# A change to a kernel

A Trainium2 kernel in raw Bass. Each change is traced through the code before it is run; then its result is given, and at the end why.

## The inputs

From the reference program:

~~~python
D_MODEL = 1024
BATCH = 1
SEQ = 256
DEPTH = 2
BRANCH_WIDTH = D_MODEL // 2
N_BRANCH = 3
POOL_WINDOWS = (2, 4, 8, 16)
POOL_GROUPS = len(POOL_WINDOWS)
POOL_WIDTH = BRANCH_WIDTH
POOL_GROUP_DIM = POOL_WIDTH // POOL_GROUPS
DA_HEAD_DIM = 64
DA_WIDTH = BRANCH_WIDTH
DA_HEADS = DA_WIDTH // (2 * DA_HEAD_DIM)
Q_BLOCK = 128
REL_BUCKETS = 32
REL_MAX_DIST = 128
RW_WIDTH = BRANCH_WIDTH
RW_HEAD_DIM = 64
RW_HEADS = RW_WIDTH // RW_HEAD_DIM
DECAY_RANK = 64
ICLR_RANK = 64
GATE_RANK = 128
RW_LOW = 2 * DECAY_RANK + 2 * ICLR_RANK + GATE_RANK
RW_SHIFT_WIDTH = 3 * RW_WIDTH + RW_LOW
RW_SPLITS = [RW_WIDTH, 2 * RW_WIDTH, 3 * RW_WIDTH,
             3 * RW_WIDTH + 2 * DECAY_RANK, 3 * RW_WIDTH + 2 * DECAY_RANK + 2 * ICLR_RANK]
GN_EPS = 64e-5
IN_SPLITS = [POOL_WIDTH, POOL_WIDTH + DA_WIDTH, POOL_WIDTH + 2 * DA_WIDTH,
             POOL_WIDTH + 3 * DA_WIDTH, POOL_WIDTH + 3 * DA_WIDTH + RW_SHIFT_WIDTH]
D_FF = 4 * D_MODEL
LN_EPS = 1e-5
GRID_W = 64
def setup_inputs(seed=0):
    out = dict(first_inputs(seed))
    for name, value in second_inputs(seed + 1).items():
        if name != "x":
            out[name + "_2"] = value
    return out
def setup_inputs(seed=0):
    import zlib
    import numpy as np
    out = dict(_drawn_inputs(seed))
    spreads = {}
    factors = {'ln0_b': 3.689,
     'pool_scale': 8.0,
     'da_lambda': 3.172,
     'da_subln_g': 8.0,
     'rw_w2': 8.0,
     'rw_a0': 8.0,
     'rw_k_k': 8.0,
     'rw_k_a': 8.0,
     'rw_r_k': 2.945,
     'rw_gn_g': 8.0,
     'rw_gn_b': 27.86,
     'b_gate': 8.0,
     'ln1_b': 3.308,
     'ln2_b': 3.36,
     'ada_b_2': 3.361,
     'norm_mix_g_2': 2.691,
     'attn_sinks_2': 64.0,
     'ssm_conv_b_2': 24.165,
     'ssm_D_2': 129.488,
     'ssm_norm_g_2': 3.747,
     'norm_ffn_g_2': 2.74}
    for name, (base, spread) in spreads.items():
        noise = np.random.default_rng([zlib.crc32(name.encode()), seed]).standard_normal(out[name].shape)
        drawn = base * np.exp(spread * noise) if base else spread * noise
        out[name] = __import__('jax').numpy.asarray(drawn.astype(out[name].dtype))
    for name, factor in factors.items():
        out[name] = (out[name] * factor).astype(out[name].dtype)
    return out
~~~

## The kernel

This version passes the check below. Parts that the changes do not touch are left out, as marked.

~~~python
from contextlib import ExitStack
import math
import numpy as np
import concourse.bass as bass
import concourse.mybir as mybir
F32 = mybir.dt.float32
ALU = mybir.AluOpType
ACT = mybir.ActivationFunctionType
AX = mybir.AxisListType
P = 128
T = 256
NT = T // P
D = 1024
KT = D // P
DEPTH = 2
# ... lines 16 to 29 left out
NBANK = 8
HB = 64
C_ID, C_ONE, C_BON, C_MSK, C_LVL, C_SCN, C_POOL, C_IDC, C_SEL = 0, 128, 256, 384, 896, 1664, 2176, 4224, 4288
# ... lines 33 to 45 left out
DI = 2 * D
NG = 8
SH = 32
O_XS, O_B, O_C, O_DT = DI, 2 * DI, 2 * DI + D, 2 * DI + 2 * D
CONV = list(range(16, 32)) + list(range(16))
# ... lines 51 to 58 stand in the diff
    with ExitStack() as ctx:
        MEM = ctx.enter_context(nc.sbuf_tensor("MEM", [P, 53200], F32))
        PS = ctx.enter_context(nc.psum_tensor("PS", [P, NBANK, 512], F32))
        sems = {}
        def S(name):
            if name not in sems:
                sems[name] = ctx.enter_context(nc.semaphore(name))
            return sems[name]
        cursor = [0]
        def mem(*shape, at=None):
            n = int(np.prod(shape))
            if at is None:
                at = cursor[0]
                cursor[0] += n
            assert at + n <= 53200, (at, n)
            ap = MEM[:, at:at + n]
            if len(shape) == 2:
                ap = ap.rearrange("p (a b) -> p a b", b=shape[1])
            elif len(shape) == 3:
                ap = ap.rearrange("p (a b c) -> p a b c", b=shape[1], c=shape[2])
            elif len(shape) == 4:
                ap = ap.rearrange("p (a b c d) -> p a b c d", b=shape[1], c=shape[2], d=shape[3])
            elif len(shape) == 5:
                ap = ap.rearrange("p (a b c d e) -> p a b c d e", b=shape[1], c=shape[2], d=shape[3], e=shape[4])
            return ap
        RING = mem(NSLOT, SLAB)
        CST = mem(5248)
        XTOK = mem(NT, D)
        XT = mem(KT, T)
        SM = mem(400)
        PV2 = mem(NPV2)
        PV = mem(DEPTH, NPV)
# ... lines 91 to 104 left out
        part = cursor[0]
# ... lines 106 to 142 left out
        R2B = R2A + 2048 + 400 + NPV2
# ... lines 144 to 147 left out
        GR = mem(2, D, at=R1 + 1664)
# ... lines 149 to 209 left out
        GSC = SM2[:, 8:24].rearrange("p (t n) -> p t n", t=2)
# ... lines 211 to 219 left out
        ident = CST[:, C_ID:C_ID + P]
# ... lines 221 to 233 left out
        MXN = SM[:, 80:96].rearrange("p (s n) -> p s n", n=2)
# ... lines 235 to 239 left out
        MOD = SM[:, 161:353].rearrange("p (l t n) -> p l t n", l=2, t=2)
# ... lines 241 to 247 stand in the diff
        DLT = mem(DEPTH, 2, 64, at=part + 4096 + 2048 + 512)
# ... lines 249 to 253 left out
        def filled(eng, by, key):
            n, who, rv = prods[key]
            assert who == by, key
            eaten[by] += 1
            assert eaten[by] == rv, ("consumed out of order", key, eaten[by], rv)
            eng.wait_ge(S("bank_filled"), n + 1)
            return PS[:, n % NBANK, :]
        def peek(eng, key):
            n, who, rv = prods[key]
            eng.wait_ge(S("bank_filled"), n + 1)
            return PS[:, n % NBANK, :]
# ... lines 265 to 267 left out
        def emptied(eng, key):
            n, who, rv = prods[key]
            eng.wait_ge(S("bank_read_by_" + who), rv)
# ... lines 271 to 274 left out
        tiled_at = {(1, 0): 1, (1, 1): 2, (1, 2): 3, (1, 3): 4, (2, 2): 5, (2, 3): 5, (2, 0): 6, (2, 1): 6, (3, 0): 7, (3, 1): 8, (4, 0): 9, (4, 1): 10}
# ... lines 276 to 279 left out
        NARROW = [(half, max(0, k0), 4 if k0 > 0 else 2) for half in range(2) for k0 in range(-2, NF2, 4)]
# ... lines 281 to 284 left out
        SEVENS = [(0, "qk", s) for s in (4, 0, 1, 2, 3)] + [(l, kind, s) for l in range(2) for s in range(NF2 // 2) for kind in ("fg", "fu") if s or kind == "fu"]
# ... lines 286 to 291 left out
        def _(pe):
            def take(key, by):
                n = len(hist)
                if n >= NBANK:
                    _, who, rv = prods[hist[n - NBANK]]
                    pe.wait_ge(S("bank_read_by_" + who), rv)
                n_read[by] += 1
                hist.append(key)
                assert key not in prods, key
                prods[key] = (n, by, n_read[by])
                return PS[:, n % NBANK, :]
            def done(ins):
                ins.then_inc(S("bank_filled"), 1)
# ... lines 305 to 376 left out
            def turn_normed(n, which=None):
                for t in which or STREAMS[n]:
                    pe.wait_ge(S("rms_normed"), normed_before[n] + NT * (STREAMS[n].index(t) + 1))
                    for c in range(4):
                        bank = take(("nT", n, t, c), ("act", "dve")[c % 2])
                        for k in range(2):
                            for q in range(NT):
                                ins = pe.transpose(bank[:, k * T + q * P:k * T + (q + 1) * P], XN[:, NT * t + q, (2 * c + k) * P:(2 * c + k + 1) * P], ident)
# ... lines 385 to 389 left out
            def ada_slab():
# ... lines 391 to 394 left out
                slabs.append([io["ada_w"][l].rearrange("(k p) n -> p k n", p=P)[:, 4 * (c % 2):4 * (c % 2) + 4, 512 * (c // 2):512 * (c // 2) + 512], 4, 512, ("ada_summed", i + 1)])
            def ada_products(n):
# ... lines 397 to 403 stand in the diff
                    o, k = place[r], (i - first) // 2
# ... lines 405 to 407 left out
            def ada_turned(n):
                first = n_turned[0]
                n_turned[0] += n
# ... lines 411 to 417 stand in the diff
            def turn_normed_tile(n, t, banks):
                pe.wait_ge(S("rms_normed"), normed_before[3] + t + 1)
                for half, bank in enumerate(banks):
                    for k in range(4):
                        kk = 4 * half + k
                        ins = pe.transpose(bank[:, k * P:(k + 1) * P], XN[:, t, kk * P:(kk + 1) * P], ident)
# ... lines 424 to 426 left out
            def turn_tile(n, t, banks):
                pe.wait_ge(S("ln_tile_done"), NT * n + t + 1)
                for half, bank in enumerate(banks):
# ... lines 430 to 446 left out
            for l in range(DEPTH):
# ... lines 448 to 802 left out
                wide(w_down[l], lambda k, t: HID[:, k, t * P:(t + 1) * P], DFF // P, lambda h, t: ("dn", l, h, t), between=True, by_token=True,
                     midway=(lambda: turn_normed(0, (1,))) if l == DEPTH - 1 else None, turn=n0 + 2 if l < DEPTH - 1 else None)
                ada_turned(ADA_DOWN + ADA_UP)
# ... lines 806 to 820 stand in the diff
                    m = min(P, cols - c * P)
# ... lines 822 to 826 left out
            def seven_products(w, c0, l, kind, s):
                n = len(seven_at)
                assert SEVENS[n] == (l, kind, s)
# ... lines 830 to 892 left out
            def down_narrow(w):
# ... lines 894 to 896 left out
                for half in range(2):
                    mine = [i for i in range(len(NARROW)) if NARROW[i][0] == half]
                    for group in [[i] for i in mine[:-2]] + [mine[-2:]]:
                        last = len(group) == 2
                        Ws = {}
                        for i in group:
                            _, k0, n = NARROW[i]
# ... lines 904 to 934 left out
                        else:
# ... lines 936 to 942 stand in the diff
                    for k in range(KT):
# ... lines 944 to 946 left out
                    emptied(pe, ("nq", 0, half))
# ... lines 948 to 958 stand in the diff
                    done(part(c, 1))
                close_slab()
# ... lines 961 to 967 stand in the diff
                    gate_by_tile(l)
                for i in FFN7[l]:
                    _, kind, s = SEVENS[i]
                    seven_products(io["ffn_gate" if kind == "fg" else "ffn_up"][l], 256 * s, l, kind, s)
# ... lines 972 to 975 left out
            W = a_slab(io["w_qkv"], QD + 256)
            emptied(pe, ("nT", 0, 1, 2))
# ... lines 978 to 984 stand in the diff
                    ins = pe.matmul(bank[:, 0:256], XT2[:, k, t * P:(t + 1) * P], W[:, k, :], start=k == 0, stop=k == KT - 1)
# ... lines 986 to 994 left out
            for i in QK7:
                seven_products(io["w_qkv"], 256 * SEVENS[i][2], 0, "qk", SEVENS[i][2])
# ... lines 997 to 999 left out
            def logits2(h):
# ... lines 1001 to 1005 left out
                for q in range(NT):
                    rows = slice(64 * q, 64 * q + 64)
# ... lines 1008 to 1048 left out
            for half in range(2):
                Ws = [b_slab(io["w_o"], 4 * j, 512 * half) for j in range(2)]
# ... lines 1051 to 1056 left out
                    done(ins)
# ... lines 1058 to 1064 stand in the diff
            def turn_conv(i):
                pe.wait_ge(S("conv_done"), CONV.index(i) + 1)
                bank = take(("ct", i), "dve")
                for n, t in enumerate(range(4) if i < 16 else (2, 3)):
                    ins = pe.transpose(bank[:, n * P:(n + 1) * P], XS[:, i % 4, t * P:(t + 1) * P], ident)
# ... lines 1070 to 1153 left out
        def _(act):
# ... lines 1155 to 1159 left out
            act.dma_start(PV2[:, :], io["pv2"]).then_inc(S("pv2_loaded"), 16)
            act.wait_ge(S("exponent_set"), 1)
            act.activation(SM[:, 369:370], EXPO, ACT.Identity)
            def copy(key, out, view=lambda b: b, func=ACT.Copy, **kw):
                b = filled(act, "act", key)
                act.activation(out, view(b), func, **kw).then_inc(S("bank_read_by_act"), 1)
            def turned(n, t):
                b = filled(act, "act", ("xT", n, t, 0))
                l, v = n // 2, V_LN + 16 * (n % 2)
                for k in range(4):
                    ins = act.activation(XT[:, k, t * P:(t + 1) * P], b[:, k * P:(k + 1) * P], ACT.Identity,
                                         bias=PV[:, l, v + 8 + k:v + 9 + k], scale=PV[:, l, v + k:v + k + 1])
# ... lines 1172 to 1176 left out
            def squares2(n, tiles=None):
                for t in tiles or RMS_TILES[n]:
                    if n:
                        act.wait_ge(S("x_tiled"), tiled_at[n, t])
                    elif t < NT:
                        act.wait_ge(S("ln_tile_done"), NT * 2 * DEPTH + t + 1)
# ... lines 1183 to 1192 stand in the diff
                for t in which or STREAMS[n]:
                    for c in (0, 2):
                        b = filled(act, "act", ("nT", n, t, c))
                        for k in range(2):
                            kk = 2 * c + k
                            ins = act.activation(XT2[:, kk, t * T:(t + 1) * T], b[:, k * T:(k + 1) * T], ACT.Identity,
                                                 bias=MODF[:, l, t, sh, kk:kk + 1], scale=GSC[:, t, kk:kk + 1])
                        ins.then_inc(S("bank_read_by_act"), 1)
            def modulated_tile(t):
                act.wait_ge(S("gains_ready"), 4)
                b = filled(act, "act", ("nq", t, 0))
                for kk in range(4):
                    ins = act.activation(XT2[:, kk, t * P:(t + 1) * P], b[:, kk * P:(kk + 1) * P], ACT.Identity,
                                         bias=MODF[:, 1, 0, 3, kk:kk + 1], scale=GSC[:, 0, kk:kk + 1])
                ins.then_inc(S("bank_read_by_act"), 1)
            for l in range(DEPTH):
                act.wait_ge(S("const_loaded"), 32)
                for t in range(NT):
                    turned(2 * l, t)
                    if t:
                        copy(("u", l, 1, 0), UTK[:, 0, 256:512], lambda b: b[:, 0:256])
                    if l == 0 and t == 0:
                        copy("bvec", BV[0:NH1, 0:512], lambda b: b[0:NH1, 0:512])
                        emptied(act, "bvec")
                        act.dma_start(io["bias_dram"], BV[0:NH1, 0:512]).then_inc(S("bias_stored"), 16)
# ... lines 1218 to 1228 stand in the diff
                    act.wait_ge(S("pv2_loaded"), 16)
                    act.activation(SC[:, :, :].rearrange("p k t -> p (k t)"), PV2[:, W_C:W_C + 16], ACT.Silu).then_inc(S("c_silu"), 1)
                for h in range(NH1):
                    copy(("q", l, h), QT[:, h, :], lambda b: b[:, 0:T], scale=0.125)
                for h in (1, 3):
                    copy(("k", l, h), KTT[:, h, :], lambda b: b[:, 0:T])
                for s in range(2):
                    for t in range(NT):
                        copy(("v", l, s, t), VA[:, t, 256 * s:256 * s + 256], lambda b: b[:, 0:256])
# ... lines 1238 to 1246 left out
                def exps(h):
                    for m in range(2):
                        act.wait_ge(S("logit_max"), 2 * (NH1 * l + h) + m + 1)
                        for q in range(NT):
                            act.activation(PR[:, 2 * (h % 2) + m, q, :], PR[:, 2 * (h % 2) + m, q, :], ACT.Exp,
                                           bias=MXN[:, 2 * h + m, q:q + 1],
# ... lines 1253 to 1327 left out
                for pair in range(4):
# ... lines 1329 to 1347 left out
                    for g in gs:
                        o = HB * (g % 2)
                        copy(("XO", l, g), AB[g % 2][o:o + HB, :, HB - o:2 * HB - o],
                             lambda b: b[o:o + HB, 0:256].rearrange("p (i n) -> p i n", i=4), scale=-1.0)
                    fill(extra[3])
                    for g in gs:
                        copy(("sa", l, g), flat(SA[g % 2][:, :, :]), lambda b: b[:, 0:256])
# ... lines 1355 to 1358 left out
                for t in range(NT):
# ... lines 1360 to 1366 stand in the diff
                    act.dma_start(SIN[:, :], io["sin"]).then_inc(S("const2_loaded"), 16)
# ... lines 1368 to 1380 stand in the diff
                act.wait_ge(S("seven_part"), 3 * i + 1)
                if i >= 2:
                    emptied(act, SEVENS[i - 2][:2] + ("a",) + SEVENS[i - 2][2:])
                act.activation(E1[:, i % 2, 0:tn], bank_of((l, kind, "a", s))[:, 0:tn], ACT.Copy).then_inc(S("p1_copied"), 1)
            def feed_forward_sevens(l):
                n = 2 * l + 1
                tn = P if l else T
                if l == 0:
# ... lines 1389 to 1395 stand in the diff
                        squares2(n, (t,))
# ... lines 1397 to 1403 stand in the diff
                for i in FFN7[l]:
                    _, kind, s = SEVENS[i]
                    if i < FFN7[l][-1]:
                        p1(i + 1)
                    if kind == "fg":
# ... lines 1409 to 1411 left out
                for half in range(2):
                    if l == 0:
                        if half:
                            emptied(act, ("p2", 0))
                        copy(("p1", half), D1[:, :, :].rearrange("p a n -> p (a n)"))
                    else:
                        if half:
                            emptied(act, ("n", 4, 0))
                        copy(("n", 0, half), N1, lambda b: b[:, 0:T])
# ... lines 1421 to 1430 stand in the diff
                    for g in range(NKV):
# ... lines 1432 to 1445 left out
            def exps2(h):
# ... lines 1447 to 1454 left out
                act.activation(ES2[:, h % 2, :], NM2[:, h % 2, :], ACT.Exp, bias=PV2[:, W_SK + h:W_SK + h + 1]).then_inc(S("p_exp"), 1)
# ... lines 1456 to 1459 left out
            for i in range(NHQ + 4):
# ... lines 1461 to 1469 left out
                if 2 <= i < NHQ + 2:
                    h = i - 2
                    for j in range(2):
                        if j == 0 and h >= 3:
                            peek(act, ("o2", h - 3))
                        copy(("px", h, j), PXTS[h % 3][:, 2 * j:2 * j + 2, :].rearrange("p a b -> p (a b)"))
# ... lines 1476 to 1482 stand in the diff
                    act.wait_ge(S("conv_summed"), p - 1)
# ... lines 1484 to 1505 left out
            act.activation(EXA[0:64, :], PV2[0:64, W_AL:W_AL + 1], ACT.Exp).then_inc(S("dt_step"), 1)
# ... lines 1507 to 1510 left out
            act.activation(WS[0:64, :], WS[0:64, :], ACT.Ln, bias=1.0).then_inc(S("dt_step"), 1)
            act.wait_ge(S("cum_ready"), 1)
            act.activation(WS[0:64, 0:T], CUM[0:64, T:2 * T], ACT.Exp, scale=-1.0, bias=TOT[0:64, :]).then_inc(S("dt_step"), 1)
# ... lines 1514 to 1593 left out
        def _(dve):
# ... lines 1595 to 1599 left out
            def read(ins):
                ins.then_inc(S("bank_read_by_dve"), 1)
# ... lines 1602 to 1624 left out
            def gains(n):
# ... lines 1626 to 1629 left out
                ins.then_inc(S("gains_ready"), 1)
                dve.wait_ge(S("gains_ready"), n + 1)
            def mean_square(n, t):
# ... lines 1633 to 1635 left out
                dve.tensor_scalar(MS2[:, t:t + 1], MS2[:, t:t + 1], 1.0 / D, EPS2, ALU.mult, ALU.add).then_inc(S("pow_asked"), 1)
# ... lines 1637 to 1661 left out
            def ada_sums(n):
                dve.wait_ge(S("c_silu"), 1)
                for _ in range(n):
# ... lines 1665 to 1670 left out
                    streams = 2 if l == 0 or c < 8 else 1
                    if i % 2:
                        dve.wait_ge(S("ada_summed"), i)
                    for k in range(4):
                        for t in range(streams):
# ... lines 1676 to 1679 left out
                                ins = dve.scalar_tensor_tensor(a, W[:, k, :], c1, a, ALU.mult, ALU.add)
# ... lines 1681 to 1686 stand in the diff
                b = filled(dve, "dve", ("mod", first))
                l, c0 = ADA[first]
                for t in range(2):
                    m = n if t == 0 or l == 0 else max(0, min(n, 8 - c0))
                    for e in range(2):
                        k = (m - e + 1) // 2
# ... lines 1693 to 1701 stand in the diff
                l, v = n // 2, V_LN + 16 * (n % 2)
# ... lines 1703 to 1735 left out
            for l in range(DEPTH):
# ... lines 1737 to 1742 left out
                if l == 0:
                    for h in range(NH1):
                        b = filled(dve, "dve", ("bias", h))
# ... lines 1746 to 1750 left out
                    read(dve.tensor_copy(MIX[:, g, :], b[:, 0:T]))
# ... lines 1752 to 1757 stand in the diff
                def maxes(h):
# ... lines 1759 to 1984 left out
                if l == DEPTH - 1:
# ... lines 1986 to 1991 left out
                dve.wait_ge(S("x_gained"), NT * (2 * l + 2))
# ... lines 1993 to 2001 stand in the diff
                    link(stats(t, 1))
                    deviation(t)
                    if l < DEPTH - 1:
                        normal(t).then_inc(S("ln_tile_done"), 1)
                        if t == 0:
# ... lines 2007 to 2012 stand in the diff
                        if t:
# ... lines 2014 to 2016 left out
                if l < DEPTH - 1:
# ... lines 2018 to 2020 left out
# ... lines 2021 to 2026 stand in the diff
            dve.memset(EPSC, EPS2)
            link(dve.tensor_scalar(NSK, PV2[:, W_SK:W_SK + 16], -1.0, None, ALU.mult))
            def residual2(name, l, tiles, n):
                if n < 3:
                    gains(n + 1)
                for half in range(2):
                    for t in range(tiles):
                        if half and t == 3:
# ... lines 2035 to 2041 stand in the diff
                        x = tile2(t)[:, c]
                        ins = dve.tensor_tensor(x, x, TM2[:, t % 2, :], ALU.add)
                        if half:
                            ins.then_inc(S("x_tiled"), 1)
# ... lines 2046 to 2049 left out
                            if n == 3:
                                dve.wait_ge(S("rms_normed"), normed_before[4] + t + 1)
                                dve.wait_ge(S("gain_loaded"), 16)
                                dve.tensor_tensor(XN[:, t, :], XN[:, t, :], GR[:, 1, :], ALU.mult).then_inc(S("out_ready"), 1)
# ... lines 2054 to 2071 left out
            def joined(i, outs, ahead):
                l, kind, s = SEVENS[i]
# ... lines 2074 to 2080 left out
                dve.tensor_tensor(U3[:, 0:tn], bank_of((l, kind, "c", s))[:, 0:tn], U2[:, 0:tn], ALU.add).then_inc(S("u_summed"), 1)
                dve.wait_ge(S("u_summed"), 2 * i + 1)
                dve.wait_ge(S("seven_part"), 3 * i + 3)
                dve.tensor_tensor(c22, bank_of((l, kind, "d", s))[:, 0:tn], U3[:, 0:tn], ALU.add)
                dve.tensor_tensor(U4[:, 0:tn], bank_of((l, kind, "d", s))[:, 0:tn], U2[:, 0:tn], ALU.add).then_inc(S("u_summed"), 1)
                ahead()
                b = filled(dve, "dve", (l, kind, "a", s))
                read(dve.tensor_tensor(c11, b[:, tn:2 * tn], E1[:, i % 2, 0:tn], ALU.add))
                b = filled(dve, "dve", (l, kind, "c", s))
                read(dve.tensor_tensor(c21, b[:, tn:2 * tn], U3[:, 0:tn], ALU.add))
                b = filled(dve, "dve", (l, kind, "d", s))
# ... lines 2092 to 2094 left out
            def feed_forward_sevens(l):
# ... lines 2096 to 2101 stand in the diff
                    modulated_tile(1)
# ... lines 2103 to 2105 left out
                for i in FFN7[l]:
                    _, kind, s = SEVENS[i]
                    up = kind == "fu"
# ... lines 2109 to 2149 left out
            def narrow_joined(n):
                def gated(c, t, cols):
                    link(dve.tensor_tensor(c, c, GR[:, 0, cols], ALU.mult))
                    return dve.tensor_tensor(XTOK[:, t, cols], XTOK[:, t, cols], c, ALU.add)
                def ended(t):
# ... lines 2155 to 2157 left out
                    dve.tensor_tensor(XN[:, t, :], XN[:, t, :], GR[:, 1, :], ALU.mult).then_inc(S("out_ready"), 1)
                narrow_weights(1)
                for i, (half, k0, m) in enumerate(NARROW):
                    if k0 + m == NF2:
                        ca, cb = slice(512 * half, 512 * half + T), slice(512 * half + T, 512 * half + 2 * T)
                        emptied(dve, ("n", 0, half))
                        b = filled(dve, "dve", ("n", 1, half))
# ... lines 2165 to 2171 stand in the diff
                        gated(NA, 0, cb)
# ... lines 2173 to 2176 left out
                        if half:
                            ins.then_inc(S("x_tiled"), 1)
# ... lines 2179 to 2191 left out
                        if half:
                            ins.then_inc(S("x_tiled"), 1)
# ... lines 2194 to 2200 left out
            def down_weights(i):
# ... lines 2202 to 2204 left out
                if i >= 2:
                    if DOWN7[i - 2][1] + DOWN7[i - 2][2] == NF2:
                        peek(dve, ("p4", DOWN7[i - 2][0]))
                    else:
                        dve.wait_ge(S("down_sums_used"), sum(a + b < NF2 for _, a, b in DOWN7[:i - 1]))
# ... lines 2210 to 2216 left out
            def down_joined(n):
                def scaled(c, stream, cols):
                    return dve.tensor_tensor(c, c, GR[:, stream, cols].unsqueeze(1).to_broadcast([P, NT, T]), ALU.mult)
                def added(c, stream, cols):
                    x = (XTOK, CTOK)[stream][:, :, cols]
# ... lines 2222 to 2224 left out
                for i, (half, k0, m) in enumerate(DOWN7):
                    if k0 + m == NF2:
                        ca, cb = slice(512 * half, 512 * half + T), slice(512 * half + T, 512 * half + 2 * T)
                        b = bank("p6", half)
                        emptied(dve, ("p1", half))
                        read(dve.tensor_tensor(D2, b, D1, ALU.add))
# ... lines 2231 to 2237 stand in the diff
                        added(DA1, 0, ca)
# ... lines 2239 to 2252 left out
                        if half:
                            ins.then_inc(S("x_tiled"), 1)
# ... lines 2255 to 2257 left out
                        if half:
                            ins.then_inc(S("x_tiled"), 1)
# ... lines 2260 to 2369 left out
            def factors(g, j):
# ... lines 2371 to 2378 left out
                dve.tensor_tensor(G, G, CBT[:, g % 2, j, :].unsqueeze(1).to_broadcast([P, 4, T]), ALU.mult).then_inc(S("gg_ready"), 1)
# ... lines 2380 to 2440 left out
        def _(pool):
            def rows(n):
                for j in range(2):
                    pool.dma_start((ROWS2 if n == 2 * DEPTH else ROWS)[:, j, :], io["ln_rows"][n, j].partition_broadcast(P)).then_inc(S("rows_loaded"), 16)
# ... lines 2445 to 2450 left out
            def power(a):
# ... lines 2452 to 2454 left out
                pool.tensor_tensor(a, a, e.to_broadcast(list(a.shape)), ALU.pow).then_inc(S("pow_done"), 1)
# ... lines 2456 to 2475 left out
            for l in range(DEPTH):
                for h in range(NH1):
                    power(RMS[:, NT * h:NT * h + NT])
                for pair in range(4):
                    for m in range(1, LEVELS):
                        for g in (2 * pair, 2 * pair + 1):
# ... lines 2482 to 2486 left out
                            ins = pool.tensor_tensor(UM[i2][:, m % 2, :, :], UT[i2][:, :, :],
                                                     LVL[:, d, m, :].unsqueeze(1).to_broadcast([P, 4, HB]), ALU.mult)
                            ins.then_inc(S("level_masked"), 1)
                pool.wait_ge(S("merged"), l + 1)
                rows(2 * l + 1)
                for t in range(NT):
                    power(RSD[:, t:t + 1])
# ... lines 2494 to 2499 stand in the diff
                if l < DEPTH - 1:
                    lora(l + 1)
                else:
                    pool.dma_start(CTOK[:, :, :], io["ctx"].rearrange("b (t p) d -> p (b t) d", p=P)).then_inc(S("ctx_loaded"), 16)
                    for t in RMS_TILES[0][:NT]:
                        power(MS2[:, t:t + 1])
                for t in range(NT):
# ... lines 2507 to 2515 stand in the diff
                pool.wait_ge(S("conv_done"), CONV.index(c) + 1)
                pool.tensor_scalar(YS[:, c, :], XS[:, c % 4, 0:T], PV2[:, W_D + c:W_D + c + 1], None, ALU.mult).then_inc(S("skip_scaled"), 1)
            def steps_masked(g):
                if g >= 1:
                    pool.wait_ge(S("gg_ready"), 2 * g)
                for j in range(NT):
                    dt = [TKV[:, 2 + j, SH * d + 4 * g:SH * d + 4 * g + 4].unsqueeze(2).to_broadcast([P, 4, P]) for d in range(2)]
                    m = [DIAG[:, d, :].unsqueeze(1).to_broadcast([P, 4, P]) for d in range(2)]
# ... lines 2524 to 2528 left out
            def ctx_weighted(g):
# ... lines 2530 to 2532 left out
                for d in range(2):
                    for t in range(NT):
                        w = TKV[:, 4 + t, SH * d + 4 * g:SH * d + 4 * g + 4].unsqueeze(2).to_broadcast([P, 4, 64])
# ... lines 2536 to 2538 left out
            for g in range(NG + 1):
# ... lines 2540 to 2544 left out
                if g < NG:
# ... lines 2546 to 2551 stand in the diff
# ... lines 2552 to 2562 left out
        def _(sp):
# ... lines 2564 to 2624 left out
def kernel(**inputs):
# ... lines 2626 to 2629 left out
    def cols(v, l):
        return v[l].reshape(-1, P).T
    pv = np.stack([np.concatenate([cols(a[k], l) for k in (
# ... lines 2633 to 2635 left out
        for l in range(DEPTH)], 1)
    rows = [(a["ln0_g"], a["ln0_b"])]
    for l in range(DEPTH):
        rows += [(a["ln1_g"][l], a["ln1_b"][l]), (a["ln2_g"][l], a["ln2_b"][l])]
    def chan(v):
        return v.reshape(-1, P).T
# ... lines 2642 to 2654 stand in the diff
        "x": a["x"], "w_in": a["w_in"], "w_branch": a["w_branch"], "w_out": a["w_out"], "w_up": a["w_up"], "w_down": a["w_down"],
        "cst": constants(), "onehot": bucket_onehot(), "flip": np.eye(P, dtype=np.float32)[::-1].copy(),
        "pv": pv, "rel_bias": a["rel_bias"], "da_lambda": a["da_lambda"], "ln_rows": np.array(rows),
        "w2": a["rw_w2"].reshape(DEPTH, P, BW), "a2": a["rw_a2"].reshape(DEPTH, P, BW), "rw_g2": a["rw_g2"],
        "pool_w": a["pool_w"].transpose(0, 2, 1, 3).reshape(DEPTH, P, BW),
    }
    arrays = {k: np.ascontiguousarray(v) for k, v in arrays.items()}
    io = {k: nc.dram_tensor(k, v.shape, F32, kind="ExternalInput").ap() for k, v in arrays.items()}
# ... lines 2663 to 2668 stand in the diff
    return r.results[0]["out"]
~~~

## The check

Each version is built for the chip and then run in the instruction-level simulator with its race detector on. The run must end, and the outputs must be finite and agree with the reference within bounds. A version can fail by a data race, a semaphore race, a deadlock, NaN or inf, wrong values, a read of memory that it has not written, or a refusal by the build. The simulator fills memory that was never written with NaN and refuses most reads of bytes that still belong to an earlier tile. The race detector takes semaphore waits and drains, with what follows from them, as order. Queue order serves between TensorE's matmuls and transposes, except in the row-tile case below; on another engine it does not order a compute instruction's write after an earlier compute instruction's read, whatever the distance. It also counts as data races, when nothing orders them, two engines on one PSUM bank and 32-partition quadrant, reads included; two matmuls from different row tiles of one tiling mode into one bank and quadrant; and two Pool instructions in which different Q7 cores both read or both write the same 16 partitions, the cores being counted from each operand's start partition. A wait on an engine's compute instruction covers its earlier compute instructions. Most reads of SBUF or PSUM bytes last written under another tensor's name are refused, padding included.

## Change 1, to the kernel above

~~~diff
--- before.py
+++ after.py
@@ -51,8 +51,9 @@
 NADA = 2 * 6 * D // 256
 ADA = [(i // (NADA // 2), i % (NADA // 2)) for i in range(NADA)]
 ADA_UP, ADA_DOWN = 12, 6
-W_AB, W_GM, W_GF, W_C, W_CW, W_CB, W_NG, W_D, W_SK, W_DTB, W_AL = 0, 96, 112, 128, 144, 240, 272, 288, 304, 320, 321
-NPV2 = 322
+W_GM, W_GF, W_C, W_CW, W_CB, W_NG, W_D, W_SK, W_DTB, W_AL = 0, 16, 32, 48, 144, 176, 192, 208, 224, 225
+NPV2 = 226
+GATES = ((0, 2, 2), (0, 5, 2), (1, 2, 1), (1, 5, 1))
 def lam_init(l):
     return 0.8 - 0.6 * math.exp(-0.3 * l)
 def build(nc, io):
@@ -241,7 +242,8 @@
         MODF = SM[:, 161:353].rearrange("p (l t k n) -> p l t k n", l=2, t=2, k=6)
         SC = SM[:, 353:369].rearrange("p (k t) -> p k t", k=KT)
         ACC = mem(9, 2, 512, at=part)
-        AROW = mem(256, at=part + 9216)
+        AROW = mem(2, 256, at=R2B + 33280)
+        BROW = mem(2, 256, at=R2B + 33792)
         assert part + 12032 <= 53200
         LAMT = SM[:, 144:160]
         DLP = mem(DEPTH, 4, 64, at=part + 4096 + 2048)
@@ -397,7 +399,7 @@
                 first = n_ada[1]
                 n_ada[1] += n
                 pe.wait_ge(S("ada_summed"), first + n)
-                bank = take(("modrow", first), "act")
+                bank = take(("modrow", first), "dve")
                 each = [(i, t) for i in range(first, first + n) for t in range(2 if ADA[i][0] == 0 or ADA[i][1] < 8 else 1)]
                 place = [32 * (2 * ((i - first) % 2) + t) for i, t in each]
                 for r, (i, t) in enumerate(each):
@@ -411,7 +413,7 @@
                 emptied(pe, ("modrow", first))
                 bank = take(("mod", first), "dve")
                 for j in range(2):
-                    ins = pe.transpose(bank[:, j * P:(j + 1) * P], AROW[:, j * P:(j + 1) * P], ident)
+                    ins = pe.transpose(bank[:, j * P:(j + 1) * P], AROW[:, first % 24 // 18, j * P:(j + 1) * P], ident)
                 done(ins)
             def normed_banks(t):
                 return [take(("nq", t, half), "dve" if half else "act") for half in range(2)]
@@ -806,15 +808,6 @@
                 ada_products(ADA_DOWN)
                 if l == DEPTH - 1:
                     ada_turned(ADA_DOWN)
-            def gate_rows(n, l, which, streams):
-                pe.wait_ge(S("mods_ready" if l else "gains_ready"), 1)
-                for t in range(streams):
-                    for half in range(2):
-                        bank = take(("gr", n, t, half), "act")
-                        for k in range(4):
-                            g = MODF[:, l, t, which, 4 * half + k:4 * half + k + 1].to_broadcast([P, P])
-                            ins = pe.matmul(bank[:, k * P:(k + 1) * P], g, ident, start=True, stop=True)
-                        done(ins)
             def channels2(w, c0, cols, keys, by, lo=0, hi=2 * T):
                 W = a_slab(w, c0, cols)
                 for c, key in enumerate(keys):
@@ -936,7 +929,6 @@
                             close_slab(("narrow_sums_used", sum(not e for e in NARROW_LAST[:group[0] + 1])))
             def gate_by_tile(l):
                 later = normed_banks(1)
-                rows = [take(("gr", 3, 0, half), "act") for half in range(2)]
                 W = a_slab(io["ffn_gate"][l], 0)
                 banks = [take(("fg", l, c), "act") for c in range(2)]
                 def part(c, t):
@@ -948,11 +940,6 @@
                 part(0, 0)
                 part(1, 0)
                 turn_normed_tile(3, 1, later)
-                for half, bank in enumerate(rows):
-                    for k in range(4):
-                        g = MODF[:, l, 0, 5, 4 * half + k:4 * half + k + 1].to_broadcast([P, P])
-                        ins = pe.matmul(bank[:, k * P:(k + 1) * P], g, ident, start=True, stop=True)
-                    done(ins)
                 for half in range(2):
                     emptied(pe, ("nq", 1, half))
                 for c in range(2):
@@ -961,7 +948,6 @@
             def feed_forward_sevens(l):
                 n = 2 * l + 1
                 if l == 0:
-                    gate_rows(n, l, 5, 2 - l)
                     turn_normed(n, (1 - l,))
                     channels2(io["ffn_gate"][l], 0, 256, [("fg", l, 0), ("fg", l, 1)], ("act",) * 2, 0, (2 - l) * T)
                 else:
@@ -978,7 +964,6 @@
             emptied(pe, ("nT", 0, 1, 3))
             for t in (2, 3, 0, 1):
                 if t == 0:
-                    gate_rows(0, 0, 2, 2)
                     turn_normed(0, (0,))
                 bank = take(("v2", t), "act")
                 for k in range(KT):
@@ -1058,7 +1043,7 @@
                 slabs[-2][3] = ("bank_filled", len(hist))
                 close_slab()
             feed_forward_sevens(0)
-            gate_rows(2, 1, 2, 1)
+            pe.wait_ge(S("mods_ready"), 1)
             turn_normed(2)
             w = io["ssm_w_in"]
             channels2(w, O_DT, 64, [("dt",)], ("dve",))
@@ -1183,10 +1168,16 @@
                     else:
                         act.wait_ge(S("ctx_loaded"), 16)
                     act.activation(XN[:, t, :], tile2(t), ACT.Square, accum_out=MS2[:, t:t + 1]).then_inc(S("tile_squared"), 1)
-            def gate_rows(n, streams):
+            def gates_stored(n):
+                l, which, streams = GATES[n]
+                part = which // 5
+                emptied(act, ("modrow", 24 * l + 18 * part))
+                k = 2 * which - 9 * part
                 for t in range(streams):
-                    for half in range(2):
-                        copy(("gr", n, t, half), GR[:, t, 512 * half:512 * half + 512])
+                    for e in range(2):
+                        row = 32 * (2 * e + t) + k
+                        act.dma_start(io["gate_dram"][n, t].rearrange("(a e n) -> e a n", a=2, e=2)[e], AROW[row:row + 2, part, :])\
+                           .then_inc(S(f"gates_stored{n}"), 16)
             def modulated(n, which=None):
                 l, sh = n // 2, 3 * (n % 2)
                 act.wait_ge(S("gains_ready"), n + 1)
@@ -1218,11 +1209,10 @@
                         act.dma_start(DLP[:, :, :, :].rearrange("p l a b -> p (l a b)"),
                                       io["da_lambda"].rearrange("l a b -> (l a b)").partition_broadcast(P)).then_inc(S("lambda_loaded"), 16)
                         act.dma_start(CST[:, C_MSK:NCST], io["cst"][:, C_MSK:NCST]).then_inc(S("tables_loaded"), 16)
-                    if l and t == 0:
-                        emptied(act, ("mod", 24 * (l - 1)))
-                        copy(("modrow", 24 * (l - 1) + 18), AROW, lambda b: b[:, 0:256])
                     for s in range(1 + t):
                         copy(("u", l, s, t), UTK[:, t, 256 * s:256 * s + 256], lambda b: b[:, 0:256])
+                if l:
+                    gates_stored(1)
                 if l == 0:
                     act.wait_ge(S("lambda_dots"), 1)
                     act.activation(LAMT[:, 4:8], LAMT[:, 0:4], ACT.Exp).then_inc(S("lambda_exp"), 1)
@@ -1360,7 +1350,6 @@
                     turned(2 * l + 1, t)
                 for f in range(DFF // P):
                     copy(("up", l, f), HID[:, f, :], lambda b: b[:, 0:T], ACT.Relu)
-                first = 24 * l
                 if l == DEPTH - 1:
                     act.dma_start(ROT[:, :], io["rot"]).then_inc(S("const2_loaded"), 16)
                     act.dma_start(COS[:, :], io["cos"]).then_inc(S("const2_loaded"), 16)
@@ -1368,13 +1357,11 @@
                     act.dma_start(AMK[:, :, :], io["amask"]).then_inc(S("const2_loaded"), 16)
                     act.dma_start(DIAG[:, :, :], io["diag"]).then_inc(S("const2_loaded"), 16)
                     squares2(0, (2, 3))
-                copy(("modrow", first), AROW, lambda b: b[:, 0:256])
+                gates_stored(2 * l)
                 if l == DEPTH - 1:
                     act.wait_ge(S("x_gained"), NT * (2 * l + 2))
                     modulated(0, (1,))
                     squares2(0, (0,))
-                    peek(act, ("mod", first))
-                    copy(("modrow", first + 18), AROW, lambda b: b[:, 0:256])
             def p1(i):
                 l, kind, s = SEVENS[i]
                 tn = P if l else T
@@ -1389,7 +1376,6 @@
                     squares2(n, (0, 1, 2))
                     modulated(n, (0,))
                     squares2(n, (3,))
-                    gate_rows(n, 2)
                     modulated(n, (1,))
                 else:
                     for t in range(NT):
@@ -1397,7 +1383,6 @@
                         if t == 0:
                             modulated_tile(t)
                     modulated_tile(1)
-                    gate_rows(n, 1)
                 for f in range(2):
                     copy(("fg", l, f), HID2[:, f, 0:2 * tn], lambda b: b[:, 0:2 * tn], ACT.Silu)
                 p1(FFN7[l][0])
@@ -1421,10 +1406,10 @@
             copy(("v2", 2), VV[:, 2, :], lambda b: b[:, 0:T])
             squares2(0, (1,))
             copy(("v2", 3), VV[:, 3, :], lambda b: b[:, 0:T])
-            gate_rows(0, 2)
             modulated(0, (0,))
             for t in range(NT):
                 copy(("v2", t), VV[:, t, :], lambda b: b[:, 0:T])
+            gates_stored(3)
             def shifted(n):
                 if n == 0:
                     act.wait_ge(S("k_roped"), 2)
@@ -1476,7 +1461,6 @@
                     copy(("pc", h), PCTS[h % 3].rearrange("p a b -> p (a b)"))
             feed_forward_sevens(0)
             squares2(2)
-            gate_rows(2, 1)
             modulated(2)
             def conv_in(p):
                 if p >= 2:
@@ -1681,6 +1665,11 @@
                         if k < 3:
                             link(ins)
                     ins.then_inc(S("ada_summed"), 1)
+            def ada_rows(first):
+                l, part = first // 24, first % 24 // 18
+                dve.wait_ge(S("ada_rows_loaded"), 16 * (l + 1))
+                b = filled(dve, "dve", ("modrow", first))
+                read(dve.tensor_tensor(AROW[:, part, :], b[:, 0:256], BROW[:, part, :], ALU.add))
             def ada_outs(n):
                 first = n_ada[1]
                 n_ada[1] += n
@@ -1693,9 +1682,8 @@
                         for j in range(2 if k else 0):
                             o = 2 * (c0 + e) + j
                             cols = slice(o, o + 4 * (k - 1) + 1, 4)
-                            bias = slice(W_AB + 48 * l + o, W_AB + 48 * l + o + 4 * (k - 1) + 1, 4)
                             q = P * j + 32 * (2 * e + t)
-                            ins = dve.tensor_tensor(MOD[:, l, t, cols], b[:, q:q + k], PV2[:, bias], ALU.add)
+                            ins = dve.tensor_copy(MOD[:, l, t, cols], b[:, q:q + k])
                 read(ins)
             def turned(n, t):
                 b = filled(dve, "dve", ("xT", n, t, 1))
@@ -1752,6 +1740,9 @@
                 for g in range(4):
                     b = filled(dve, "dve", ("ya", l, g))
                     read(dve.tensor_scalar(YA[:, g, :], b[:, 0:T], pv(V_PS + g), None, ALU.mult))
+                if l:
+                    for n in range(2):
+                        dve.wait_ge(S(f"gates_stored{n}"), 32 * GATES[n][2])
                 dve.memset(ZT[:, :, 0:1], 0.0)
                 link(dve.memset(ZT[:, :, T + 1:T + 2], 0.0))
                 dve.nop().then_inc(S("y_halo"), 1)
@@ -1993,9 +1984,9 @@
                 for t in range(NT):
                     residual("dn", l, 0, t)
                     stats(t, 0)
+                ada_rows(24 * l)
                 if l == DEPTH - 1:
                     modulated(0, (1,))
-                peek(dve, ("modrow", 24 * l))
                 ada_sums(ADA_DOWN)
                 for t in range(NT):
                     residual("dn", l, 1, t)
@@ -2007,6 +1998,7 @@
                             turned(2 * l + 2, 0)
                         else:
                             ada_outs(ADA_UP + ADA_DOWN)
+                            ada_rows(24 * l + 18)
                     else:
                         dve.wait_ge(S("rows_loaded"), 32 * (2 * DEPTH + 1))
                         link(normal(t))
@@ -2021,6 +2013,7 @@
             mean_square(0, 1)
             rms_scaled(0, 1)
             ada_outs(ADA_UP + ADA_DOWN)
+            ada_rows(24 * (DEPTH - 1) + 18)
             ada_outs(ADA_DOWN)
             settle()
             dve.nop().then_inc(S("mods_ready"), 1)
@@ -2035,7 +2028,7 @@
                             modulated(n + 1, (0,))
                         b = filled(dve, "dve", (name, l, half, t))
                         if half == 0 and t == 0:
-                            emptied(dve, ("gr", n, tiles // NT - 1, 1))
+                            dve.wait_ge(S(f"gates_loaded{n}"), 16 * GATES[n][2])
                         c = slice(512 * half, 512 * half + 512)
                         read(dve.tensor_tensor(TM2[:, t % 2, :], b, GR[:, t // NT, c], ALU.mult))
                         settle()
@@ -2096,6 +2089,8 @@
                 n = 2 * l + 1
                 tn = P if l else T
                 if l == 0:
+                    for m in range(2, 4):
+                        dve.wait_ge(S(f"gates_stored{m}"), 32 * GATES[m][2])
                     modulated(n, (1,))
                     emptied(dve, ("nT", n, 1, 2))
                 else:
@@ -2165,7 +2160,7 @@
                         link(dve.tensor_tensor(N2, b[:, 0:T], N1, ALU.add))
                         read(dve.tensor_tensor(N3, b[:, T:2 * T], N2, ALU.add))
                         settle()
-                        emptied(dve, ("gr", n, 0, 1))
+                        dve.wait_ge(S(f"gates_loaded{n}"), 16 * GATES[n][2])
                         b = filled(dve, "dve", ("n", 2, half))
                         link(dve.tensor_tensor(NA, b[:, 0:T], N3, ALU.add))
                         read(dve.tensor_tensor(N4, b[:, 0:T], N2, ALU.add))
@@ -2231,7 +2226,7 @@
                         b = bank("p2", half)
                         read(dve.tensor_tensor(DA1, b, D1, ALU.add))
                         settle()
-                        emptied(dve, ("gr", n, 1, 1))
+                        dve.wait_ge(S(f"gates_loaded{n}"), 16 * GATES[n][2])
                         link(scaled(DA1, 0, ca))
                         b = bank("p7", half)
                         read(dve.tensor_tensor(D3, b, D2, ALU.add))
@@ -2494,6 +2489,7 @@
                 gained(2 * l + 1)
                 pool.wait_ge(S("x_gained"), NT * (2 * l + 2))
                 rows(2 * l + 2)
+                pool.dma_start(BROW[:, :, :], io["ada_rows"][l]).then_inc(S("ada_rows_loaded"), 16)
                 for f in range(DFF // P):
                     emptied(pool, ("up", l, f))
                     pool.tensor_tensor(HID[:, f, :], HID[:, f, :], HID[:, f, :], ALU.mult).then_inc(S("hid_squared"), 1)
@@ -2507,9 +2503,16 @@
                     power(RSD[:, t:t + 1])
                 if l < DEPTH - 1:
                     gained(2 * l + 2)
+            def gates_loaded(n):
+                pool.wait_ge(S(f"gates_stored{n}"), 32 * GATES[n][2])
+                if n:
+                    pool.wait_ge(S("x_tiled"), max(v for (m, _), v in tiled_at.items() if m == n))
+                for t in range(GATES[n][2]):
+                    pool.dma_start(GR[:, t, :], io["gate_dram"][n, t].partition_broadcast(P)).then_inc(S(f"gates_loaded{n}"), 16)
             for n in range(3):
                 for t in RMS_TILES[n][0 if n else NT:]:
                     power(MS2[:, t:t + 1])
+                gates_loaded(n)
             pool.wait_ge(S("cum_stored"), 32)
             emptied(pool, ("tk",))
             def skip(c):
@@ -2546,6 +2549,7 @@
                     skip(2 * g)
             for t in RMS_TILES[3]:
                 power(MS2[:, t:t + 1])
+            gates_loaded(3)
             pool.dma_start(GR[:, 1, :], io["final_g"].partition_broadcast(P)).then_inc(S("gain_loaded"), 16)
             for s in range(NF2 // 2):
                 pool.wait_ge(S("hid2_multiplied"), NF2 // 2 + s + 1)
@@ -2642,13 +2646,19 @@
     w2 = "_2"
     cpad = lambda v: np.concatenate([v.reshape(-1, 1), np.zeros((64, 1), np.float32)], 0)
     pv2 = np.concatenate([
-        chan(a["ada_b_2"][0]), chan(a["ada_b_2"][1]), chan(a["norm_mix_g_2"]), chan(a["norm_ffn_g_2"]),
+        chan(a["norm_mix_g_2"]), chan(a["norm_ffn_g_2"]),
         np.stack([chan(a["c_2"]), chan(a["c_ctx_2"])], 2).reshape(P, 16),
         chan(a["ssm_conv_w_2"][0]), chan(a["ssm_conv_b_2"]), chan(a["ssm_norm_g_2"]), chan(np.repeat(a["ssm_D_2"][0], 64)),
         np.broadcast_to(a["attn_sinks_2"], (P, NHQ)), cpad(a["ssm_dt_bias_2"]), cpad(a["ssm_A_log_2"])], 1)
     cos, sin, rot = rope_tables()
+    ada_rows = np.zeros((DEPTH, P, 2, 256), np.float32)
+    for l in range(DEPTH):
+        for k in range(12):
+            for e in range(2):
+                for t in range(2):
+                    ada_rows[l, 32 * (2 * e + t) + k % 9, k // 9] = a["ada_b_2"][l, 512 * k + 256 * e:512 * k + 256 * e + 256]
     arrays = {
-        "pv2": pv2, "ctx": a["ctx_2"], "ada_w": a["ada_w_2"], "w_qkv": a["attn_w_qkv_2"][0], "w_o": a["attn_w_o_2"][0],
+        "pv2": pv2, "ada_rows": ada_rows, "ctx": a["ctx_2"], "ada_w": a["ada_w_2"], "w_qkv": a["attn_w_qkv_2"][0], "w_o": a["attn_w_o_2"][0],
         "ssm_w_in": a["ssm_w_in_2"][0], "ssm_w_out": a["ssm_w_out_2"][0], "ffn_gate": a["ffn_w_gate_2"], "ffn_up": a["ffn_w_up_2"],
         "ffn_down": a["ffn_w_down_2"], "final_g": a["final_norm_g_2"], "cos": cos, "sin": sin, "rot": rot, "amask": attention_mask(),
         "diag": np.stack([np.triu(np.ones((P, P), np.float32)), np.tril(np.ones((P, P), np.float32))], 1),
@@ -2663,6 +2673,7 @@
     io["bias_dram"] = nc.dram_tensor("bias_dram", (NH1, 512), F32, kind="Internal").ap()
     io["cum_dram"] = nc.dram_tensor("cum_dram", (64, T), F32, kind="Internal").ap()
     io["ecf_dram"] = nc.dram_tensor("ecf_dram", (64, T), F32, kind="Internal").ap()
+    io["gate_dram"] = nc.dram_tensor("gate_dram", (4, 2, D), F32, kind="Internal").ap()
     io["out"] = nc.dram_tensor("out", (1, T, D), F32, kind="ExternalOutput").ap()
     build(nc, io)
     r = run_bass_kernel_spmd(nc, [arrays], core_ids=[0])
~~~

### Trace

1. Hunks in order.
- Constants: `W_AB` goes, `NPV2` 322→226, `GATES` is new.
- `AROW` becomes (2, 256) at `R2B + 33280`; `BROW` is new at `R2B + 33792`.
- PE: `modrow` banks go to reader "dve"; the transpose reads `AROW[:, first % 24 // 18, ...]`; the `gr` banks and `gate_rows` go; `pe.wait_ge(S("mods_ready"), 1)` stands before `turn_normed(2)`.
- ACT: `gates_stored(n)` sends AROW rows to `gate_dram`; both `modrow` copies and the `gr` copies go.
- DVE: `ada_rows(first)` adds BROW to the bank into AROW; `ada_outs` copies without bias; waits on `gates_stored{n}` and `gates_loaded{n}` are added; `peek(dve, ("modrow", 24*l))` goes.
- Pool: BROW load per layer, `gates_loaded(n)` broadcasts into GR.
- Host: `ada_rows`, `gate_dram`, shorter `pv2`.

2. PV2 columns. The two gains are 16 columns each, so C starts at 32, CW at 48 with 96 columns, CB at 144 with 32, NG 176, D 192, SK 208, DTB 224, AL 225. The sum is 226 and equals `NPV2`.

3. Bias row layout. PE places chunk i at row `32 * (2*((i-first)%2)+t)` plus `(i-first)//2`. With first = 24l the nine k are 0..8; with 24l+18 they are 0..2. The host writes row `32*(2*e+t) + k % 9`, part `k // 9`, for columns `512*k + 256*e`. Trips k=0, k=8, k=11 give (part 0, 0), (part 0, 8), (part 1, 2). They match, and the transposed rows already carry the bias that `ada_outs` used to add.

4. Gate rows. For which=2, part is 2//5=0 and k=4, covering 512-chunks 4 and 5, columns 2048..3071. For which=5, part 1 and k=10-9=1, chunks 10 and 11, columns 5120..6143. The destination view `"(a e n) -> e a n"` gives runs at 512a+256e, as the rows hold. Two DMAs per stream add 32, so the waits for `32 * GATES[n][2]` are exact: 64, 64, 32, 32. Loads add 16 per stream, and `16 * GATES[n][2]` agrees.

5. New operands. `tensor_tensor(AROW, b, BROW)` has one PSUM input, one SBUF input and an SBUF output; the Trainium skill's PSUM page allows VectorE at most one PSUM tensor input, which this keeps. The DMAs touch SBUF and DRAM only. BROW is loaded on all 128 partitions, zeros included, and is waited for with `16 * (l + 1)`.

6. AROW reuse. Does l=1's `ada_rows(24)` overwrite part 0 while the l=0 store is in flight? DVE waits for `gates_stored0` at 64 and `gates_stored1` at 64 after the `ya` reads of l=1, which comes before. PE's transpose of the old AROW is covered by the read of `("mod", 0)`. What else occupies the bytes at R2B + 33280 stands in lines left out.

7. GR reuse. `gates_loaded(1)` waits for `x_tiled` 4, n=2 for 6, n=3 for 8. These values follow the residual passes that read the preceding GR contents. For n=0 only `gates_stored0` and the preceding pow operations stand before the load; the overlap of `R1 + 1664` with older buffers is not printed.

8. Reader change for the first `modrow` of each layer. DVE now consumes `("modrow", 24l)` after the two half-0 `dn` banks and before `nT`; ACT used to consume it before `nT` too. PE's place for the 18-product call is among left-out lines, so the `eaten` order there stays open.

9. Second `modrow`, l=0. PE runs `ada_turned(18)`, `ada_products(6)`. DVE at t=1 runs `ada_outs(18)`, then `ada_rows(18)`. The orders agree, and PE's next need, `emptied` of modrow 18 in a later `ada_turned`, is met without further input.

10. Second `modrow`, l=1, first=42. PE at the end of the loop body runs `ada_turned(ADA_DOWN + ADA_UP)`, `ada_products(ADA_DOWN)`, and, as l == DEPTH-1, `ada_turned(ADA_DOWN)`. The last begins with `emptied(pe, ("modrow", 42))`. The bank is now taken with "dve", so PE stands at `bank_read_by_dve` until DVE performs `ada_rows(42)`. Only after that does PE reach `W = a_slab(io["w_qkv"], ...)` and the loop `for t in (2, 3, 0, 1)` that fills `("v2", 2)`.

11. Where does DVE perform `ada_rows(24 * (DEPTH - 1) + 18)`? After the layer loop: `mean_square(0, 1)`, `rms_scaled(0, 1)`, `ada_outs(ADA_UP + ADA_DOWN)`, then `ada_rows(...)`. The mean square of tile 1 uses `MS2[:, 1:2]`, the accumulator output of ACT's Square, signalled by `tile_squared`. The wait line itself is among 1633–1635, but the value comes from ACT and the passing code was race-free, so DVE must wait for that square.

12. Where does ACT square tile 1? The calls for n=0 are `squares2(0, (2, 3))` and `squares2(0, (0,))` in the last layer, then after the layer loop `copy(("v2", 2), ...)` followed by `squares2(0, (1,))`. The copy starts with `filled(act, "act", ("v2", 2))`, a wait for PE's bank. ACT executes its stream in order, so the square of tile 1 cannot start before PE fills `v2` 2.

13. Could the ring be broken elsewhere? In the version before, ACT itself read modrow 42 with `copy(("modrow", first + 18), AROW, ...)` at the end of its layer loop, ahead of `v2`; PE's `emptied` was met by ACT, and `ada_outs` after `mean_square` held nothing PE needed yet. Now the chain is: PE waits for DVE's read of modrow 42; DVE waits at `mean_square(0, 1)` for ACT's square of tile 1; ACT waits for `("v2", 2)`; PE issues that only after its first wait. No earlier DVE read can raise the count to its value, since `bank_read_by_dve` rises once per bank in order and modrow 42 has its own number. The ring closes on every schedule.

14. Remaining places. The later DVE waits for `gates_stored2` and `gates_stored3` and the Pool loads lie beyond the stop. `mods_ready` before `turn_normed(2)` only replaces the wait inside the removed `gate_rows(2, ...)`.

15. Ranking. The open layout and order questions of steps 6 to 8 rest on lines left out. The ring of steps 10 to 13 is certain from printed lines plus the data dependence of `MS2`. The forecast is a stop with PE, DVE and ACT waiting on one another at the hand-over to the second program.

Verdict before the run: it deadlocks (chance of passing: 4 in 100).

### Result

The version deadlocked.

~~~text
DeadlockException: Deadlock detected!
simulate(): machine quiescent with 20 timeline(s) still parked — deadlock:
  core 0 I-12077: parked on SemWait { wait: SyncWait { sync_type: semaphore, id: 102, ant_name: Some("bank_filled"), wait_mode: sem_ge_imm, wait_value: Some(852), wait_reg: None }, receive_overhead_ns: 8 }
  core 0 I-15519: parked on SemWait { wait: SyncWait { sync_type: semaphore, id: 175, ant_name: Some("tile_squared"), wait_mode: sem_ge_imm, wait_value: Some(4), wait_reg: None }, receive_overhead_ns: 7 }
[cut]
~~~

## Trying a fix

Steps 10 to 13 found this ring: `tile_squared` >= 4 is DVE's wait in `mean_square(0, 1)`, and `bank_filled` >= 852 fits ACT at `("v2", 2)`. PE's line is cut. A repair must read modrow 42 before that square is awaited; moving both DVE calls keeps the bank order.

~~~diff
--- before.py
+++ after.py
@@ -2011,8 +2011,8 @@
                     ada_outs(ADA_DOWN)
             rms_scaled(0, 0)
+            ada_outs(ADA_UP + ADA_DOWN)
+            ada_rows(24 * (DEPTH - 1) + 18)
             mean_square(0, 1)
             rms_scaled(0, 1)
-            ada_outs(ADA_UP + ADA_DOWN)
-            ada_rows(24 * (DEPTH - 1) + 18)
             ada_outs(ADA_DOWN)
             settle()
~~~

DVE reads mod 24 and modrow 42 before it waits for tile 1, so PE passes its wait, fills `("v2", 2)`, and ACT can square the tile. The sequence of DVE bank reads is unchanged, and the sums that PE needs are made earlier. The risk is a race the stop hid: GR and AROW now hold data earlier than before, over buffers whose lines are left out. Chance of passing: 72 in 100.

The patched version passed the check.

The run confirms that the moved reads open the ring; the patched version was not run on a chip. The patch cures the fault and keeps the whole change. It puts the square's follow-up on DVE behind two bank reads. The try's "A repair must read modrow 42 before that square is awaited" is too strict: moving ACT's `squares2(0, (1,))` ahead of its copy of `("v2", 2)` would also open this ring. The forecast's "GR and AROW now hold data earlier" is false for GR: no load of GR was moved, and `gates_loaded(0)` still follows the `power` calls for tiles 0 and 1.

## Why change 1 failed

An engine executes its waits in its own order, so a bank's reader may not wait, ahead of that read, for anything the producer supplies only after it. Before the change ACT read modrow 42 at the end of its layer loop, ahead of both the copy of `v2` 2 and the square. The Trainium skill's page on debugging hangs names an unsatisfiable set of semaphore waits as a hang cause, so a chip would hang too (not run).

The trace in hindsight. The forecast was right. Steps 10 to 13 decided it, and they hold. Step 1 miscounts: the diff removes three `modrow` copy calls from ACT, not two; the forecast does not rest on that count.

Step 11 inferred a wait from left-out lines, and the message bears it out. Steps 6 to 8 left open the bytes around `R2B + 33280`, the overlap at `R1 + 1664` and PE's place for the 18-product call. The failing run did not settle the first two. The patched version, which keeps those lines, raised no complaint about any of them.

To carry over. When a bank's reader moves to another engine, list what that engine waits for before the new read, and check whether any of it depends on work that the producer issues only after waiting for that read.
